# A change to a kernel

A Trainium2 kernel in raw Bass. Each change is traced through the code before it is run; then its result is given, and at the end why.

## The inputs

From the reference program:

~~~python
D_MODEL = 1024
BATCH = 1
SEQ = 256
DEPTH = 2
GRID_W = 64
CTX_LEN = 256
HEAD_DIM = 64
NA_HEADS = 8
NA_WIN_H = 8
NA_WIN_W = 16
GQA_Q_HEADS = 8
GQA_KV_HEADS = 2
GQA_REP = GQA_Q_HEADS // GQA_KV_HEADS
NA_WIDTH = NA_HEADS * HEAD_DIM
GQA_Q_WIDTH = GQA_Q_HEADS * HEAD_DIM
GQA_KV_WIDTH = GQA_KV_HEADS * HEAD_DIM
IN_SIZES = (NA_WIDTH, NA_WIDTH, NA_WIDTH, GQA_Q_WIDTH, GQA_KV_WIDTH, GQA_KV_WIDTH, D_MODEL, D_MODEL)
IN_COLS = sum(IN_SIZES)
IN_SPLITS = tuple(int(v) for v in np.cumsum(IN_SIZES)[:-1])
D_FF = -(-(8 * D_MODEL) // (3 * 256)) * 256
Q_BLOCK = 128
ROPE_THETA = 10000.0
EPS = 1e-6
SCALE = HEAD_DIM ** -0.5
CHUNK = 64
N_HEADS_FOX = 6
N_HEADS_SB = 5
N_HEADS_DSA = 5
W_FOX = N_HEADS_FOX * HEAD_DIM
W_SB = N_HEADS_SB * HEAD_DIM
W_DSA = N_HEADS_DSA * HEAD_DIM
KV_LATENT = 128
N_IDX_HEADS = 4
IDX_DIM = 64
TOPK_MAX = 256
ROPE_THETA_2 = 500000.0
ROPE_DIM = HEAD_DIM // 4
D_FF_2 = 2816
N_BRANCH = 3
_drawn_inputs = setup_inputs
def setup_inputs(seed=0):
    out = dict(first_inputs(seed))
    for name, value in second_inputs(seed + 1).items():
        if name != "x":
            out[name + "_2"] = value
    return out
def setup_inputs(seed=0):
    import zlib
    import numpy as np
    out = dict(_drawn_inputs(seed))
    spreads = {}
    factors = {'norm1': 4.241,
     'na_rpb': 4.119,
     'q_gain': 8.0,
     'k_gain': 7.967,
     'g_ffn1_2': 3.015,
     'g_kv_latent_2': 7.344,
     'g_idx_k_2': 4.015,
     'g_ffn2_2': 4.574,
     'g_final_2': 2.772}
    for name, (base, spread) in spreads.items():
        noise = np.random.default_rng([zlib.crc32(name.encode()), seed]).standard_normal(out[name].shape)
        drawn = base * np.exp(spread * noise) if base else spread * noise
        out[name] = __import__('jax').numpy.asarray(drawn.astype(out[name].dtype))
    for name, factor in factors.items():
        out[name] = (out[name] * factor).astype(out[name].dtype)
    return out
~~~

## The kernel

This version passes the check below. Parts that the changes do not touch are left out, as marked.

~~~python
import itertools
from contextlib import ExitStack
import concourse.bass as bass
import numpy as np
from concourse import mybir
F32 = mybir.dt.float32
F32R = mybir.dt.float32r
ALU = mybir.AluOpType
ACT = mybir.ActivationFunctionType
AX_X = mybir.AxisListType.X
P = 128
S = 256
D = 1024
KC = D // P
DH = 64
DEPTH = 2
# ... lines 17 to 27 left out
RING = 4
SLOT = 2048
SQ = 2 * S
LIN = 3
S_BANKS = (3, 4)
T_BANKS = (5, 6)
V_BANK = 7
MOD_BANK, TURN_BANK = 3, 4
# ... lines 36 to 105 left out
    put("tri", q <= k)
    put("later", p[:, None] >= p[None, :])
    return con
class Fill:
    def __init__(self, bank, room, full, taken):
        self.bank, self.room, self.full, self.taken = bank, room, full, taken
class Piece:
    def __init__(self, n, s, src, length):
        self.n, self.s, self.length = n, s, length
        self.srcs = src if isinstance(src, list) else [(0, length, src)]
        self.slot, self.landed = n % RING, 0
        self.ahead = 0
class Plan:
# ... lines 119 to 125 stand in the diff
    def fill(self, bank, takers=1):
        f = Fill(bank, self.taken[bank], self.full[bank] + 1, self.taken[bank] + takers)
        self.full[bank], self.taken[bank] = f.full, f.taken
# ... lines 129 to 134 stand in the diff
        self.in_slot[p.slot] += 16 * len(p.srcs)
        p.landed = self.in_slot[p.slot]
        self.pieces.append(p)
        if split:
            self.splits.append(p)
        return p
    def count(self, name, n=1):
        self.counts[name] = self.counts.get(name, 0) + n
        return self.counts[name]
    def look_ahead(self):
        done = 0
        for p in self.pieces:
            if p.s is not None:
# ... lines 148 to 150 left out
            if nxt and nxt.s < own + 1 and nxt.n <= p.n + RING - 1:
                done += 1
            p.ahead = done
def hybrid_kernel(nc, xt, vec_d, con_d, tables_d, rpb, w, out):
    with ExitStack() as ctx:
# ... lines 156 to 167 left out
        ring = [sb(f"ring{i}", SLOT) for i in range(RING)]
# ... lines 169 to 173 left out
        logits = sb("logits", 2048)
        prob_t = sb("prob_t", 2048)
# ... lines 176 to 189 left out
        ring_lo = [over(f"ring_lo{i}", SLOT, r_at + 4 * SLOT * i) for i in range(RING)]
        hid_hi, hid_lo = over("hid_hi", FT * S, a_at), over("hid_lo", FT * S, a_at + 4 * FT * S)
        tmp = [prob_t[:, i * SQ:(i + 1) * SQ] for i in range(4)]
        sq = [logits[:, i * SQ:(i + 1) * SQ] for i in range(2)]
        sq_sum = logits[:, 3 * SQ:4 * SQ]
        def merged(b, m):
            a = logits if m % 4 >= 2 else prob_t
# ... lines 197 to 223 left out
        first_mod_in = [arena[:, i * SLOT:(i + 1) * SLOT] for i in range(4)] + [bias_t[:, 0:SLOT], bias_t[:, SLOT:2 * SLOT], tables[:, 0:SLOT], prob_t]
        def normed(st, c):
            return y1[:, c * SQ:(c + 1) * SQ] if st["ahead"] else tmp[c % 4]
# ... lines 227 to 234 left out
        def at_T(a, c, T, o=0, n=None):
# ... lines 236 to 246 left out
        landed = [sem(f"slot{i}_landed") for i in range(RING)]
# ... lines 248 to 253 left out
        piece_begun, w_hi_ready, w_lo_ready = sem("piece_begun"), sem("w_hi_ready"), sem("w_lo_ready")
# ... lines 255 to 272 left out
        plan = Plan()
        add, fill, linear, piece, count = plan.add, plan.fill, plan.linear, plan.piece, plan.count
        feats, last_u, kv_last, units, own, loaded = {}, [None], [None], {}, [], []
        def mod_src(l, j, c):
            return w["mod"][l].rearrange("(u k) p n -> k p u n", k=2)[c // 4][:, 4 * j:4 * j + 4, c % 4 * 512:(c % 4 + 1) * 512]
        def first_src(half, v_, k):
            return w["mod"][0].rearrange("(u k) p n -> k p u n", k=2)[k][:, 2 * v_ + half, :].rearrange("p (u n) -> p u n", u=4)
        def mod_unit(l, j, aside=False, f=None, f2=None):
            f = f or fill(MOD_BANK)
            for c in range(KC):
                m = add("mod", l=l, j=j, c=c, f=f)
                if aside:
                    m.update(p=None, used=count("mod_used", 1 if c < KC - 1 else 0), **loaded[len(own)])
                    own.append(m)
# ... lines 287 to 293 stand in the diff
        def mod_rows(l, units):
            to_sum, to_turn, summed_by = [], [], {}
            def behind():
                for total in to_sum:
                    add("mod_sum", **total)
                turns = [add("mod_turn", l=l, j=t["j"], of=t["f"], f=fill(TURN_BANK)) for t in to_turn]
                to_turn[:] = [t for t in to_sum if t["half"]]
                to_sum.clear()
                return turns
            for j, vecs in units:
                f = fill(MOD_BANK)
                for c in range(KC):
                    behind()
                    half = c // 4
                    m = add("mod_acc", c=c, vecs=vecs, acc=count("mod_acc", 2 * vecs), before=summed_by.get(half if vecs == 1 else 1),
                            **loaded[len(own)])
                    own.append(m)
                    if c % 4 == 3:
                        total = dict(j=j, half=half, vecs=vecs, f=f, acc=m["acc"], sums=None if half else count("mod_sums"))
                        to_sum.append(total)
# ... lines 314 to 318 left out
        def mod_loads(l, js, bufs, after=None, src=mod_src):
            for i in range(KC * len(js)):
                k = len(loaded)
                loaded.append(dict(buf=bufs[k % 2], slot=k % 2, landed=16 * (k // 2 + 1)))
                yield add("mod_load", src=src(l, js[i // KC], i % KC), before=own[k - 2] if k > 1 else None,
                          after=after if i < 2 else None, **loaded[k])
        def some(unit, n):
            for _ in range(n):
                next(unit, None)
        def in_turn(unit, loads, n):
            for _ in range(n):
                next(unit, None)
                next(loads, None)
        def amps(l, which):
            add("amp", l=l, which=which, n=count("amp"))
        def sums(T, two=False):
            return dict(T=T, two=two, added=plan.counts["sq_added"], f=fill(V_BANK), n=count("norm"))
        def spread(T, two=False):
            return dict(f2=fill(T_BANKS[0]), g=fill(T_BANKS[1]) if two else None)
        def half_norm(l, which, s, stride=SQ):
            n = dict(l=l, which=which, s=s, stride=stride, f2=fill(T_BANKS[s]), g=None, base=plan.counts["h"], y=plan.counts.get("norm_y", 0),
# ... lines 340 to 349 left out
        def by_stream(tiles, terms, g, src, l, which, among):
            def tile(p, c, m, s, **kw):
                return add("resid", pieces=[p], tiles=[(c, linear())], T=S, s=s, how="mod", parts=[[(0, at, k) for at, k in terms(m)]],
                           g=g, xd=[None], nxt=[prep(c, S, "stats", s=s)], src=src, **kw)
            last = tiles[-1][0]
            for i, (p, c, m) in enumerate(tiles):
                tile(p, c, m, 0, quiet=i > 0, hold=p is last)
            x = half_norm(l, which, 0)
            add("half_row", n=x)
            for (p, c, m), (mids, first, behind) in zip(tiles, among):
                half_chunks(x, *first)
                tile(p, c, m, 1, quiet=True, mids={at: (what, x) for at, what in mids})
                for what in behind:
                    if isinstance(what, str):
                        add(what, p=last)
# ... lines 365 to 370 left out
            nxt.append(add("ahead_lo", p=None))
            half_chunks(y, 2, 5)
            return x, y, nxt
        def full_norm(T, l, which, ahead=False):
            n = dict(sums(T), **spread(T))
            n = dict(l=l, which=which, base=plan.counts.get("h", 0), y=plan.counts.get("norm_y", 0),
                     nf=plan.counts.get("norm_full", 0), ahead=ahead, **n)
            if ahead:
                return add("norm_row", **n)
            apply_norm(n)
        def apply_norm(n):
            T = n["T"]
            add("apply" if n["ahead"] else "norm", **{k: x for k, x in n.items() if k != "kind"})
# ... lines 384 to 387 left out
        def prep(c, T, kind, g=None, s=None):
# ... lines 389 to 397 left out
        def feat(name, src, chunks, T, length=SLOT, fresh=None, norm=None, l=0):
            p = piece(src, length)
            together = fresh is not None and not norm
            both = [linear() for _ in chunks] if together else []
            for i, c in enumerate(chunks):
                f = both[i] if together else linear()
                feats[name, c] = f
                if norm:
                    norm.update((spread if i else sums)(**norm["of"]))
                add("feat", name=name, p=p, c=c, i=i, n=len(chunks), T=T, f=f, fresh=fresh if i == 0 else None, norm=norm, l=l,
                    tiles=[f] if not together else [] if i else both, stride=S if name[0] == "2" else SQ)
                yield c
        def run_all(*tiles):
            for t in tiles:
                for _ in t:
                    pass
        def tok(name, src, n, length, cols, T, dst, scaled=False, n_out=None):
            ps_ = [piece(src[k], length) for k in range(n)]
            fs = [linear() if n == 1 else fill(3 + t) for t in range(T // P)]
            feats[name, 0] = fs[-1]
            add("tok", pieces=ps_, cols=cols, T=T, dst=dst, fs=fs, scaled=scaled, n=n_out or cols)
        def gate_up(src, i, T, fresh=None, norm=None, scaled=False):
            p = piece(src, SLOT)
            a = linear()
            if norm:
                norm.update(sums(**norm["of"]))
            u = linear()
            if norm:
                norm.update(spread(**norm["of"]))
# ... lines 427 to 429 left out
        def resid(srcs, tiles, T, how, parts, g=None, nxt=None):
            pieces, tiles = [piece(s, n) for s, n in srcs], [(c, linear()) for c in tiles]
            xd = [count("x_done") if how == "half" else None for _ in tiles]
            add("resid", pieces=pieces, tiles=tiles, T=T, how=how, parts=parts, g=g, xd=xd,
                nxt=[prep(c, T, *nxt) if nxt else None for c, _ in tiles])
        def attention(pairs):
            steps = []
            for p in pairs:
                p["steps"] = []
                for t in range(2):
                    a = count("step") - 1
                    p["steps"].append(dict(p=p, t=t, a=a, nk=P if p["causal"] and t == 0 else p["nk"],
# ... lines 442 to 444 left out
        def att(g, n=1):
            for _ in range(n):
                steps, i = g["steps"], g["i"]
                if i >= len(steps) + 4:
                    return
                for c, args in g["split"]:
                    add("y_split", args=args, n=count("y"), after=c["V"], pad=c.get("pad"))
                g["split"] = []
                g["i"] += 1
                if i < len(steps):
                    steps[i]["S"] = [fill(S_BANKS[h]) for h in range(steps[i]["p"]["heads"])]
                if 3 <= i < len(steps) + 3 and steps[i - 3]["t"] == 1:
                    p = steps[i - 3]["p"]
                    p["V"] = fill(V_BANK)
                    if p["done"]:
                        g["split"].append((p, p["done"]))
                if 2 <= i < len(steps) + 2:
                    steps[i - 2]["T"] = [fill(T_BANKS[h]) for h in range(steps[i - 2]["p"]["heads"])]
                if i < len(steps) + 3:
                    add("att", steps=steps, i=i)
        def rope(chunks, block, need=()):
            add("rope", block=block, chunks=[(b, a, low, fill(T_BANKS[i % 2]), count("rope")) for i, (b, a, low) in enumerate(chunks)],
                need=need, tb=turned_by if block == 1 else turned_by2)
        def head_norm(chunks, sel, root, low=(0,) * 6):
            return dict(chunks=chunks, sel=sel, root=root, low=low, T=chunks[0][2], n=count("hnorm"), sq=[count("hsquares") for _ in chunks])
# ... lines 470 to 472 left out
        def head_sums(hn):
            hn["f"] = fill(T_BANKS[0])
            add("head_sums", hn=hn)
        def head_spread(hn, *which):
            for i in which:
                hn["last"] = fill(T_BANKS[i % 2])
                add("head_spread", hn=hn, i=i, f=hn["last"])
        def first_tiles(f):
            n = dict(sq=count("squares", KC), f=fill(V_BANK), f2=fill(T_BANKS[0]), T=SQ, two=False, n=count("norm"), ahead=True)
            tiles = [(piece(f[i], SLOT), [linear(), linear() if i == 0 else fill(T_BANKS[1])]) for i in range(2)]
            order = [(i, half) for half in range(2) for i in range(2)]
            n.update(y=0, y_taken=n["f2"], h=0)
# ... lines 485 to 487 left out
            banks = [[fill(b) for b in (MOD_BANK, TURN_BANK)] for _ in range(2)]
            turned = [fill(V_BANK) for _ in range(2)]
# ... lines 490 to 494 left out
            def turn(half):
                add("first_turn", half=half, of=banks[half], f=turned[half])
                n["amp", half] = count("amp")
            def split(j):
                i, half = order[j]
                add("first_split", p=tiles[i][0], half=half, j=j)
# ... lines 501 to 503 left out
            def parts(i, *chunks):
                for c in chunks:
                    add("first_part", p=tiles[i][0], fs=tiles[i][1], c=c, j=order.index((i, c // 4)), n=n)
# ... lines 507 to 529 left out
            return banks[1][1], tiles
        def first_tiles_out(tiles):
            for i, (p, fs) in enumerate(tiles):
                if i:
                    add("ahead", p=p)
                for k, f in enumerate(fs):
                    feats["naq", 2 * i + k] = f
                    add("first_out", c=2 * i + k, f=f)
        def first_block(l):
            last = l == DEPTH - 1
            T = S if last else SQ
            f = w["w_in"][l]
            if l == 0:
                turned, first = first_tiles(f)
# ... lines 544 to 547 left out
            q = [feat("gq", f[4 + i], [2 * i, 2 * i + 1], T, fresh=fresh - KC if last and i == 0 else None) for i in range(2)]
            k = feat("gk", f[6].rearrange("p (k n) -> p k n", k=KC)[:, :, DH:DH + P], [0], SQ, length=KC * P, fresh=fresh if last else None)
            nq = [feat("naq", f[i], [2 * i, 2 * i + 1], T) for i in range(2)] if last else []
            nk = [feat("nak", f[2 + i], [2 * i, 2 * i + 1], SQ) for i in range(2)]
# ... lines 552 to 554 left out
            def na_pair(i, q0, k0, nk):
                return dict(q=naq[:, i * 512 + q0:i * 512 + q0 + S], k=nak[:, i * 512 + k0:i * 512 + k0 + nk], nk=nk, heads=2,
                            v=lambda c, h: nav[:, (k0 // P + c) * 512 + (2 * i + h) * DH:(k0 // P + c) * 512 + (2 * i + h + 1) * DH],
                            y=y1[:, i * 512 + q0:i * 512 + q0 + S], causal=False, after=(feats["nav", 0],), na=8 * (l + 1),
                            bias=(lambda h, t: (2 * i + h) * 512 + t * S) if k0 == 0 else None, wide=True, done=ready(i, q0))
            def gq_pair(i, q0, k0, nk):
                g = i // 2
                return dict(q=gq[:, i * 512 + q0:i * 512 + q0 + S], k=gk, key_at=lambda h: (0 if h == g else SQ) + k0, nk=nk, heads=2,
                            v=lambda c, h: gv[:, (k0 // P + c) * P + g * DH:(k0 // P + c) * P + (g + 1) * DH],
                            y=y1[:, (4 + i) * 512 + q0:(4 + i) * 512 + q0 + S], causal=False, bias=None, done=ready(4 + i, q0),
                            after=(feats["gv", 0],), rope=plan.counts["rope"], swapped=2 * l + 2)
            def ready(c, q0):
                return None if T == SQ and q0 == 0 else (y1[:, c * SQ:c * SQ + T], y1_hi(c, T), y1_lo[:, c * SQ:c * SQ + T])
            def values():
                run_all(feat("gvf", w["w_gv"][l][0], [0], SQ, length=KC * P))
                yield
# ... lines 571 to 577 stand in the diff
                    for c in t:
# ... lines 579 to 596 stand in the diff
                for t in [k] + q:
# ... lines 598 to 636 stand in the diff
                    a["p"] = plan.items[-1]["p"]
                plan.items[-1].update(mids={18: ("sums", ny), 30: ("spread", ny)}, odd=nx["odd"])
                next(q[0])
                half_chunks(ny, 5, KC + 2)
                run_all(*q)
                for _ in k:
                    plan.items[-1]["odd"] = ny["odd"]
                add("na_bias", l=1, n=1, after=plan.items[-1]["f"])
                hn = head_norm(norm_chunks(), "sum_heads", hroot)
                head_squares(hn, 0, 1)
                run_all(nq[0])
                head_squares(hn, 2, 3)
                run_all(nq[1])
                head_squares(hn, 4)
                run_all(nk[0])
                head_sums(hn)
                run_all(nk[1])
                head_spread(hn, 0, 1, 2)
                vals = values()
                next(vals)
                head_spread(hn, 3, 4)
                tok("nav", w["w_nav"][l], 2, SLOT, 512, SQ, nav)
                next(vals)
                rope(ropes, 1, need=(hn["last"],))
                add("keys_swap", n=plan.counts["rope"] - 4)
                g = attention([na_pair(i, 0, 0, SQ) for i in range(4)] + [gq_pair(i, 0, 0, SQ) for i in range(4)])
            while g["i"] < len(g["steps"]) + 4:
                att(g)
                next(gates, None)
            run_all(gates)
            amps(l, 1)
            for u in range(4):
                pp = piece(w["pab"][l][u], SLOT)
                prods = [[linear() for b in range(2)] for m in range(2)]
# ... lines 671 to 673 left out
            if l == 0:
                mods = units[1, 0] = mod_rows(1, ((0, 2), (1, 1), (2, 1)))
                units[1] = mod_loads(1, range(3), (bias_t[:, 0:SLOT], bias_t[:, SLOT:2 * SLOT]), src=mod_half)
                some(units[1], 2)
            src = (h_hi, h_lo, SQ, "mg", plan.counts["mg"] - KC)
            for u in range(4 if last else 2):
                resid([(w["wo"][l][u], SLOT)], (2 * u, 2 * u + 1), T, "mod",
                      [[(0, (k * 2 + m) * P, k) for k in range(KC)] for m in range(2)], (l, 16), ("stats", None, 0 if last else None))
                plan.items[-1].update(src=src)
            if last:
# ... lines 684 to 694 left out
            for half in range(2):
                for i in range(FT // 2):
# ... lines 697 to 702 left out
                    in_turn(mods, units[1], 1 if i else 0)
                add("hidden", T=T, n=plan.counts["hid"], i=FT // 2 - 1, prev=last_u[0])
                down = w["ffn_out"][l]
                for c in range(6 if half else KC):
# ... lines 707 to 710 left out
                    in_turn(mods, units[1], 1 if half else 0)
# ... lines 712 to 716 left out
        def ffn(w_in, w_out, how, g, nxt, fresh=None, norm=None, odd=None):
            for i in range(FT):
# ... lines 719 to 721 left out
                if i == 0 and norm and norm["of"].get("two"):
# ... lines 723 to 728 left out
        def defer(two=False):
            return dict(of=dict(T=S, two=two))
        def second_block(l):
# ... lines 732 to 737 left out
            def chunks(i, **kw):
# ... lines 739 to 741 left out
                return feat(f"2f{l}", src, list(pair), S, **kw)
            def fc(c):
                return feats[f"2f{l}", c]
            def index(t):
                add("index", t=t, after=plan.counts["rope"], twice=plan.counts["key_twice"], fs=[fill(T_BANKS[h % 2]) for h in range(4)],
                    n=[count("relu") for _ in range(4)])
            foxes = []
            def fox(*hs):
                for h in hs:
                    foxes.append(fill(T_BANKS[h % 2]))
                    add("fox_bias", h=h, f=foxes[-1], ls=plan.counts["fox_ls"])
            zs = []
            def stick_z(*hs):
                for h in hs:
                    zs.append(fill(S_BANKS[h % 2]))
                    add("stick_z", h=h, f=zs[-1], n=5 * l + h, after=fc(10))
            accs = []
            def stick_acc(*hs):
                for h in hs:
                    accs.append(fill(T_BANKS[h % 2]))
                    add("stick_acc", h=h, f=accs[-1], n=5 * l + h)
            run_all(chunks(0, fresh=plan.counts["h"], norm=defer()), chunks(1))
# ... lines 764 to 769 left out
            next(t)
            head_sums(hn)
            run_all(t)
            add("fox_ls", l=l, after=feats[f"vb{l}", 0], n=count("fox_ls"))
            t = chunks(3)
            next(t)
            head_spread(hn, 0, 1)
            run_all(t)
            kv = [fill(b) for b in (T_BANKS[0], T_BANKS[1], V_BANK)]
            add("kvup", l=l, fs=kv, need=hn["last"])
            kv_last[0] = kv[-1]
            t = chunks(4)
            next(t)
            rope([(feat2, KX * S, DH), (feat2, QI * S, 0), (feat2, (QI + 1) * S, 0)], 2, need=(hn["last"],))
            add("key_twice", n=plan.counts["rope"] - 2, k=count("key_twice"))
            run_all(t)
            rope([(feat2, 12 * S, 0), (feat2, 13 * S, 0), (feat2, QX * S, DH), (kc2, 0, 0)], 2, need=(fc(QX), kv[0]))
            run_all(feat(f"2f{l}", [(0, P, cols(5, 0, P))], [10], S, length=KC * P))
            index(0)
            t = chunks(5)
            next(t)
# ... lines 791 to 793 left out
            run_all(t)
# ... lines 795 to 797 left out
            next(t)
            add("index_round")
            stick_z(4)
            run_all(t)
            add("index_round")
            t = chunks(7)
            next(t)
            add("stick_ln", n=5 * l, zs=zs)
            run_all(t)
# ... lines 807 to 810 left out
            for _ in range(4):
# ... lines 812 to 815 left out
            def stick_pv(i):
                sv[i] = fill(V_BANK)
# ... lines 818 to 822 left out
            def fox_pair(i):
                return dict(q=feat2[:, i * S:(i + 1) * S], k=feat2[:, (3 + i) * S:(4 + i) * S], nk=S, heads=2, after=(feats[f"va{l}", 0], fc(5)),
                            v=lambda c, h: va2[:, c * 384 + (2 * i + h) * DH:c * 384 + (2 * i + h + 1) * DH], own=foxes, done=y2_of(i),
                            y=y2[:, i * S:(i + 1) * S], causal=True, bias=lambda h, t: (2 * i + h) * 512 + t * S, wide=False)
            def dsa_pair(i):
                return dict(q=feat2[:, (12, 13, QX)[i] * S:((12, 13, QX)[i] + 1) * S], k=kc2, low=DH if i == 2 else 0, nk=S, heads=2 if i < 2 else 1, after=(kv[-1],),
# ... lines 829 to 832 left out
            for u in range(12):
                for c in feat(f"2g{l}", f[9 + u], [2 * u, 2 * u + 1], S):
# ... lines 835 to 847 left out
                    elif c % 3:
                        if c < 6:
                            stick_split(c - 4)
                        att(g)
                    elif c == 6:
                        stick_split(2)
            att(g, 16)
            ydone = plan.counts["y"]
            for m in range(KC):
                p = piece(w["up"][l][m], 9 * P)
                add("merge2", m=m, p=p, fs=[linear() for _ in range(3)], y=ydone, mg=count("mg"), part=count("mg_part"),
# ... lines 859 to 876 left out
        def _(sp):
# ... lines 878 to 887 left out
            for p in plan.pieces:
# ... lines 889 to 891 left out
                if p.n >= RING:
                    sp.wait_ge(piece_begun, p.n - RING + 2)
                for a, n, src in p.srcs:
                    dst = ring[p.slot][:, 0:p.length]
# ... lines 896 to 905 left out
        def _(pe):
# ... lines 907 to 919 left out
            def product(fs, n, groups, fresh=None, need=None, at_col=0, mids={}, more=False, hold=False, odd=None):
                for f in fs:
                    room(f)
                left = [3 * sum(len(terms) for _, terms in groups)] * len(fs)
                first, at_mm = left[0], 0
                for p, terms in groups:
# ... lines 926 to 931 left out
                    for wpart, part, (at, hi, lo, rows, c), k in order:
                        h = 1 if not by_chunk or at[k] + P > p.length // 2 else 0
# ... lines 934 to 946 left out
                        mm = pe.matmul(ps[fs[k].bank][:, at_col:at_col + n], (hi_w if wpart == "hi" else lo_w)[0:rows, at[k]:at[k] + P],
                                       hi if part == "hi" else lo, start=left[k] == first, stop=left[k] == 1)
                        left[k] -= 1
                        if left[k] or more:
# ... lines 951 to 969 left out
            def pe_spread(n):
                nt = n["T"] // P
                pe.wait_ge(rstd_ready, n["n"])
                for f, o in ((n["f2"], n.get("s", 0) * 2), (n["g"], nt)):
# ... lines 974 to 1008 left out
            def pe_first_turn(st):
# ... lines 1010 to 1012 left out
                for v_, of in enumerate(st["of"]):
                    taken(of)
# ... lines 1015 to 1018 left out
            def pe_first_part(st):
# ... lines 1020 to 1023 left out
                for wpart, part in (("hi", "hi"), ("lo", "hi"), ("hi", "lo")):
# ... lines 1025 to 1029 left out
                    for k, f in enumerate(fs):
# ... lines 1031 to 1066 left out
            def pe_mod_turn(st):
                f = st["f"]
                taken(st["of"])
# ... lines 1070 to 1080 left out
            def pe_feat(st):
                if st["tiles"]:
                    product(st["tiles"], st["T"], from_h(st["p"], [(st["i"] + k) * P for k in range(len(st["tiles"]))], st["T"],
# ... lines 1084 to 1086 left out
            def pe_gate_up(st):
                if "streams" in st:
                    for s, n in enumerate(st["streams"]):
# ... lines 1090 to 1095 left out
                for i, f in enumerate((st["a"], st["u"])):
# ... lines 1097 to 1099 left out
            def pe_tok(st):
                T, cols, n = st["T"], st["cols"], len(st["pieces"])
                per = KC // n
                for j, p in enumerate(st["pieces"]):
                    pe.wait_ge(w_hi_ready, 2 * p.s + 2)
                    pe.wait_ge(w_lo_ready, 2 * p.s + 2)
                    for t, f in enumerate(st["fs"]):
# ... lines 1107 to 1117 left out
            def pe_head_sums(st):
# ... lines 1119 to 1121 left out
                for i, (_, _, T, _, _) in enumerate(hn["chunks"]):
# ... lines 1123 to 1126 left out
            def pe_head_spread(st):
                hn, f, i = st["hn"], st["f"], st["i"]
                pe.wait_ge(hrecips, hn["n"])
                if not spread_seen:
                    spread_seen.append(1)
# ... lines 1132 to 1136 left out
            def pe_rope(st):
                pe.wait_ge(s_tables, 16 * st["block"])
                taken(*st["need"])
                for buf, at, low, f, _ in st["chunks"]:
# ... lines 1141 to 1143 left out
            def pe_att(st):
                steps, at = st["steps"], st["i"]
                def scores(i):
# ... lines 1147 to 1154 left out
                    for h, f in enumerate(sp_["S"]):
# ... lines 1156 to 1158 left out
                        pe.matmul(ps[f.bank][:, 0:sp_["nk"]], p["q"][a, t * P:(t + 1) * P], p["k"][a, k0:k0 + sp_["nk"]],
                                  start=True, stop=True).then_inc(psum_full[f.bank], 1)
                def turn(i):
                    sp_ = steps[i]
                    a = sp_["a"]
                    for h, f in enumerate(sp_["T"]):
                        pe.wait_ge(probs_r, 2 * a + h + 1)
                        room(f)
                        for c in range(sp_["nk"] // P):
                            o = (a % 2) * 1024 + h * 512 + c * P
                            mm = pe.transpose(ps[f.bank][:, c * P:(c + 1) * P], logits[:, o:o + P], ident)
                        mm.then_inc(psum_full[f.bank], 1)
                def values(i):
# ... lines 1172 to 1176 left out
                    n = p["nk"] // P
# ... lines 1178 to 1180 left out
                    for c, o, e, start, stop in runs:
                        for h in range(p["heads"]):
                            mm = pe.matmul(ps[f.bank][DH * h:DH * h + DH, o:e], p["v"](c, h),
                                           prob_t[:, h * 1024 + c * S + o:h * 1024 + c * S + e], start=start, stop=stop,
# ... lines 1185 to 1200 left out
            def pe_merge2(st):
                at = 0
                for b, f in enumerate(st["fs"]):
# ... lines 1204 to 1206 left out
                    for c in range(3 * b, 3 * b + 3):
                        terms.append(([c * P], y2_hi[:, c * S:(c + 1) * S], y2_lo[:, c * S:(c + 1) * S], P, c))
                    product([f], S, [(st["p"], terms)])
            def pe_resid(st):
                hi, lo, stride, ready, base = st["src"]
                tiles, parts = [[f] for _, f in st["tiles"]], [[[x] for x in p] for p in st["parts"]]
                first = st["tiles"][0][0] == 0
                if first and len(tiles) == 2:
                    tiles, parts = [tiles[0] + tiles[1]], [list(zip(*st["parts"]))]
                for m, fs in enumerate(tiles):
                    o = (st.get("s") or 0) * S
                    groups = [(p, [([x[1] for x in xs], at_T(hi, k, stride, o, st["T"]), at_T(lo, k, stride, o, st["T"]), P, k)
                                   for xs in parts[m] for i, _, k in xs[:1] if i == j]) for j, p in enumerate(st["pieces"])]
                    product(fs, st["T"], groups, mids=st.get("mids", {}), hold=st.get("hold", False), need=(mg_ready if ready == "mg" else hid_ready, base) if first and m == 0 else None)
            def pe_kvup(st):
# ... lines 1222 to 1227 left out
                for t, f in enumerate((b, c)):
# ... lines 1229 to 1238 left out
            def pe_index(st):
# ... lines 1240 to 1242 left out
                nk = (t + 1) * P
                for h, f in enumerate(st["fs"]):
# ... lines 1245 to 1247 left out
                    pe.matmul(ps[f.bank][:, 0:nk], feat2[a, o:o + P], feat2[a, (KX if h % 2 else KI) * S:][:, 0:nk], start=True, stop=True)\
# ... lines 1249 to 1258 left out
            def pe_stick_acc(st):
# ... lines 1260 to 1262 left out
                m = prob_t[:, h * 384:(h + 1) * 384]
# ... lines 1264 to 1267 left out
            def pe_stick_pv(st):
                f = st["f"]
                room(f)
                for h in range(2 * st["i"], min(2 * st["i"] + 2, 5)):
                    pe.wait_ge(z_a, st["n"] + h + 1)
                    o = ps[f.bank][DH * (h % 2):DH * (h % 2) + DH, :]
                    z = logits[:, h * 384:(h + 1) * 384]
# ... lines 1275 to 1279 left out
            do = dict(first_norm=pe_first_norm, first_mod=pe_first_mod, first_turn=pe_first_turn, first_part=pe_first_part,
                      half_row=pe_half_row, norm=pe_norm, norm_row=pe_norm, end=pe_norm, mod=pe_mod, mod_sum=pe_mod_sum, gv=pe_gv, mod_turn=pe_mod_turn, feat=pe_feat, gate_up=pe_gate_up, tok=pe_tok,
                      head_sums=pe_head_sums, head_spread=pe_head_spread, rope=pe_rope, att=pe_att, merge1=pe_merge1,
# ... lines 1283 to 1288 left out
        def _(act):
# ... lines 1290 to 1298 left out
            def ahead(p):
                while split[0] < p.ahead:
# ... lines 1301 to 1305 left out
                    n = q.length // 2
# ... lines 1307 to 1340 left out
            def act_first_rows(st):
# ... lines 1342 to 1345 left out
                else:
                    taken(n["f2"])
# ... lines 1348 to 1370 left out
            def act_half_chunk(st):
                n, c = st["n"], st["k"]
                l, which, s = n["l"], n["which"], n["s"]
                if c < KC:
                    if c < KC - 1:
                        act.wait_ge(norm_y, n["y"] + c + 1)
                    else:
                        taken(n["f2"])
# ... lines 1379 to 1385 left out
            def act_apply(st):
# ... lines 1387 to 1391 left out
                for c in range(KC):
                    if c < KC - 1:
                        act.wait_ge(norm_y, st["y"] + c + 1)
                    else:
                        taken(st["f2"])
                    if st["ahead"]:
# ... lines 1398 to 1405 left out
            def act_feat(st):
                ahead(st["p"])
# ... lines 1408 to 1412 left out
                dst = gates1(st["l"], c) if st["name"] == "gate" else at_T(
# ... lines 1414 to 1417 left out
            def act_tok(st):
                for p in st["pieces"]:
                    ahead(p)
                for t, f in enumerate(st["fs"]):
# ... lines 1422 to 1424 left out
            def act_ahead(st):
                ahead(st["p"])
# ... lines 1427 to 1434 left out
            def act_gate_up(st):
                ahead(st["p"])
# ... lines 1437 to 1450 left out
            def act_resid(st):
                for p in () if st.get("quiet") else st["pieces"]:
                    ahead(p)
                for d, n, (_, f) in zip(st["nxt"], st["xd"], st["tiles"]):
# ... lines 1455 to 1460 left out
            def act_head_squares(st):
                hn, i = st["hn"], st["i"]
                buf, at, T, _, f = hn["chunks"][i]
# ... lines 1464 to 1471 left out
            def act_keys_swap(st):
                act.wait_ge(rope_ready, st["n"])
                for to, of in ((0, DH), (DH, 0)):
                    act.activation(gk[to:to + DH, SQ:2 * SQ], gk[of:of + DH, 0:SQ], ACT.Copy).then_inc(keys_swapped, 1)
            def act_att(st):
                steps, at = st["steps"], st["i"]
                def exps(i):
                    sp_ = steps[i]
                    a = sp_["a"]
                    for h, f in enumerate(sp_["S"]):
                        taken(f)
                        o = (a % 2) * 2 + h
                        lg = logits[:, (a % 2) * 1024 + h * 512:(a % 2) * 1024 + h * 512 + sp_["nk"]]
                        act.activation(lg, lg, ACT.Exp, scale=-1.0, bias=stat[:, o:o + 1], accum_out=stat[:, 4 + o:5 + o])\
                            .then_inc(exp_r, 1)
                def copy_turned(i):
                    sp_ = steps[i]
                    f, n, t = sp_["T"][0], sp_["nk"] // P, sp_["t"]
                    full(f)
                    act.activation(prob_t[:, 0:1024].rearrange("p (c q) -> p c q", q=S)[:, 0:n, t * P:(t + 1) * P],
# ... lines 1492 to 1504 left out
            def act_y_split(st):
                y, hi, _ = st["args"]
# ... lines 1507 to 1510 left out
            def act_merge1(st):
# ... lines 1512 to 1519 left out
                ahead(st["pp"])
# ... lines 1521 to 1525 left out
            def act_merge2(st):
# ... lines 1527 to 1536 left out
                ahead(st["p"])
# ... lines 1538 to 1555 left out
            def act_index(st):
                nk = (st["t"] + 1) * P
                for f, n in zip(st["fs"], st["n"]):
# ... lines 1559 to 1561 left out
                    act.activation(relu_t[:, n % 2 * S:n % 2 * S + nk], ps[f.bank][:, 0:nk], ACT.Relu).then_inc(psum_taken[f.bank], 1)
            def act_stick_z(st):
                h, n = st["h"], st["n"]
                z, wb = logits[:, h * 384:(h + 1) * 384], prob_t[:, h * 384:(h + 1) * 384]
# ... lines 1566 to 1569 left out
            def act_stick_ln(st):
                for h in range(5):
                    act.wait_ge(z_exp, st["n"] + h + 1)
                    wb = prob_t[:, h * 384:(h + 1) * 384]
                    act.activation(wb, wb, ACT.Ln, bias=ones[:, 0:1]).then_inc(z_ln, 1)
            def act_stick_acc(st):
                h = st["h"]
                taken(st["f"])
                z = logits[:, h * 384:(h + 1) * 384]
# ... lines 1579 to 1586 left out
            do = dict(first_squares=act_first_squares, first_norm=act_first_norm, first_split=act_first_split, first_rows=act_first_rows, first_out=act_first_out,
                      half_row=act_half_row, half_chunk=act_half_chunk, norm=act_norm, norm_row=act_norm_row, apply=act_apply, gv=act_gv, ahead=act_ahead, ahead_hi=act_ahead, feat=act_feat, tok=act_tok, gate_up=act_gate_up,
                      hidden=act_hidden, resid=act_resid, head_squares=act_head_squares, head_sums=act_head_sums, keys_swap=act_keys_swap, att=act_att,
# ... lines 1590 to 1595 left out
        def _(pool):
# ... lines 1597 to 1689 left out
        def _(dve):
# ... lines 1691 to 1699 left out
            def ahead(p, keep=0):
# ... lines 1701 to 1894 left out
                    dve.tensor_tensor(at_T(h_lo, c, st["T"]), normed(st, c), plain(at_T(h_hi, c, st["T"])), ALU.subtract)\
                        .then_inc(h_lo_ready, 1)
            def dve_feat(st):
# ... lines 1898 to 1903 left out
                gate = st["name"][1] == "g"
# ... lines 1905 to 1948 left out
                for c, f in st["tiles"]:
# ... lines 1950 to 1976 left out
            def dve_head_spread(st):
                f = st["f"]
                buf, at, T, gain, _ = st["hn"]["chunks"][st["i"]]
# ... lines 1980 to 1995 left out
            def dve_att(st):
# ... lines 1997 to 2003 left out
                def softmax_in(i):
                    sp_ = steps[i]
                    p, t, a, nk = sp_["p"], sp_["t"], sp_["a"], sp_["nk"]
# ... lines 2007 to 2108 left out
            def dve_index(st):
                t = st["t"]
                nk = (t + 1) * P
# ... lines 2112 to 2172 left out
def layout(inputs):
# ... lines 2174 to 2196 left out
    def second_in(m):
        c = {n: m[:, at2[i]:at2[i + 1]] for i, n in enumerate(parts2)}
        feat = pairs(np.concatenate([c["q_a"], c["k_a"], pad(c["q_b"], 1, 384), pad(c["k_b"], 1, 384),
# ... lines 2200 to 2267 left out
~~~

## The check

Each version is built for the chip and then run in the instruction-level simulator with its race detector on. The run must end, and the outputs must be finite and agree with the reference within bounds. A version can fail by a data race, a semaphore race, a deadlock, NaN or inf, wrong values, a read of memory that it has not written, or a refusal by the build. The simulator fills memory that was never written with NaN and refuses most reads of bytes that still belong to an earlier tile.

## Change 1, to the kernel above

~~~diff
--- before.py
+++ after.py
@@ -119,7 +119,7 @@
     def __init__(self):
         self.items, self.pieces, self.splits = [], [], []
         self.full, self.taken, self.lin, self.counts = [0] * 8, [0] * 8, 0, {}
-        self.in_slot = [0] * RING
+        self.in_slot, self.held = [0] * RING, None
     def add(self, kind, **kw):
         self.items.append(dict(kind=kind, **kw))
         return self.items[-1]
@@ -129,6 +129,8 @@
         return f
     def linear(self):
         self.lin += 1
+        if (self.lin - 1) % LIN == self.held:
+            self.lin += 1
         return self.fill((self.lin - 1) % LIN)
     def piece(self, src, length, split=True):
         p = Piece(len(self.pieces), len(self.splits) if split else None, src, length)
@@ -287,7 +289,7 @@
                 else:
                     m.update(p=piece(mod_src(l, j, c), SLOT, False))
                 yield m
-            add("mod_turn", l=l, j=j, of=f, f=f2 or fill(TURN_BANK))
+            add("mod_turn", l=l, j=j, of=f, f=f2 or linear())
         def mod_half(l, j, c):
             n, h, k = 4 * j + c // 4 * 2, c % 4 // 2, c % 2 * 2 * 512
             return w["mod"][l].rearrange("(n h) p m -> h p n m", h=2)[h][:, n:n + 2, k:k + 1024]
@@ -571,7 +573,7 @@
                 feats["gv", 0] = fill(V_BANK)
                 yield add("gv", f=feats["gv", 0], after=feats["gvf", 0])
             gate_tiles = []
-            for u in range(8):
+            for u in range(8) if last else (6, 7, 0, 1, 2, 3, 4, 5):
                 gate_tiles.append(feat("gate", f[7 + u], [2 * u, 2 * u + 1], T, l=l))
             def gate():
                 for t in gate_tiles:
@@ -579,18 +581,12 @@
                         yield c
             gates = gate()
             if l == 0:
-                unit, loads = mod_unit(0, 1, True), mod_loads(0, (1,), (logits, prob_t), turned)
-                some(loads, 2)
                 first_tiles_out(first)
-                in_turn(unit, loads, 2)
-                for t in nk:
-                    for i, _ in enumerate(t):
-                        in_turn(unit, loads, 1 + i)
+                run_all(*nk)
                 add("tables", n=1, after=feats["nak", 0])
                 add("na_bias", l=0, n=0, after=feats["nak", 0])
                 vals = values()
                 next(vals)
-                some(unit, 1)
                 tok("nav", w["w_nav"][l], 2, SLOT, 512, SQ, nav)
                 next(vals)
                 g = attention([na_pair(i, 0, 0, SQ) for i in range(4)] + [na_pair(i, S, S, S) for i in range(4)])
@@ -598,39 +594,55 @@
                     for _ in t:
                         att(g)
                 hn = head_norm(norm_chunks(), "sum_heads", hroot)
-                unit = mod_unit(0, 2, f=linear(), f2=linear())
+                def mods(unit, last=False):
+                    some(unit, 2)
+                    if last:
+                        plan.held = None
+                        some(unit, 1)
+                def held_unit(j):
+                    f = linear()
+                    plan.held = f.bank
+                    return mod_unit(0, j, f=f)
+                unit = held_unit(1)
                 head_squares(hn, 0, 1, 2, 3)
                 att(g)
-                some(unit, 1)
+                mods(unit)
                 head_squares(hn, 4)
                 att(g)
-                some(unit, 1)
+                mods(unit)
                 head_sums(hn)
                 att(g)
-                some(unit, 1)
+                mods(unit)
                 att(g)
-                some(unit, 1)
+                mods(unit, True)
                 head_spread(hn, 0, 1, 2)
                 att(g)
-                some(unit, 1)
+                unit = held_unit(2)
+                next(gates)
                 head_spread(hn, 3, 4)
                 att(g)
-                some(unit, 1)
+                mods(unit)
+                att(g)
+                next(gates)
                 rope(ropes[:3], 1, need=(hn["last"],))
                 add("keys_swap", n=plan.counts["rope"] - 2)
                 att(g)
-                some(unit, 1)
+                mods(unit)
                 rope(ropes[3:], 1, need=(hn["last"],))
                 att(g)
-                some(unit, 1)
-                add("ahead", p=plan.pieces[-1])
-                last_mod = unit
+                next(gates)
+                att(g)
+                mods(unit)
+                att(g)
+                next(gates)
                 g2 = attention([gq_pair(i, 0, 0, SQ) for i in range(4)] + [gq_pair(i, S, S, S) for i in range(4)])
                 g["steps"] += g2["steps"]
                 att(g)
-                some(last_mod, 1)
-                while g["i"] < 19:
+                mods(unit, True)
+                left, tiles = len(g["steps"]) + 4 - g["i"], 12
+                for i in range(left):
                     att(g)
+                    some(gates, (i + 1) * tiles // left - i * tiles // left)
             else:
                 next(q[0])
                 for a in nxt:
~~~

### Trace

1. Hunks in order.
 - `Plan.__init__` adds `held`.
 - `linear()` skips the held bank among banks 0 to 2.
 - `mod_turn` defaults to `linear()` instead of bank 4.
 - Layer 0 creates gate tiles in the order 6, 7, 0..5.
 - The aside unit 1 (loads into `logits` and `prob_t`) is removed.
 - Units 1 and 2 both go through the weight ring (`piece(mod_src(l, j, c), SLOT, False)`) with a held accumulator bank. Gate chunks sit between the halves of unit 2, and the remaining gate chunks are spread over the attention tail. `add("ahead", p=plan.pieces[-1])` is dropped.

2. Can `linear()` give out the held bank? With LIN = 3, take lin = 3k when `held_unit` runs. `f` gets bank 0, and held = 0. The next call makes lin 3k+2, bank 1; then bank 2. The following call gives index 0, equal to held, so lin goes up once more and bank 1 is returned. Banks 1 and 2 alternate. In the printed lines banks 0 to 2 are reached only through `linear()`, so no other fill enters the accumulator's bank while it is open. Closed by the skip line.

3. Is the unit consumed exactly? `mod_unit` yields after each of KC = 8 chunks, and a ninth `next` adds `mod_turn`. Each unit has four `mods` calls: 2+2+2+2, with one more on the last, which makes 9. `plan.held = None` is set before that ninth step, so `mod_turn`'s `linear()` may return the accumulator's own bank. `pe_mod_turn` begins with `taken(st["of"])`, so the accumulator has been evacuated before its bank is written again. This closes.

4. Does `attention` get its steps in time? The first group has 8 pairs × 2 = 16 steps. The loop over `[k] + q` calls `att` 1+2+2 = 5 times. The calls from `head_squares` to the last `next(gates)` number 11, so `i` is 16 when `g["steps"] += g2["steps"]` runs. The next `att` fills `steps[16]`, which then exists. After that one call, left = 32+4−17 = 19 and 12 gate chunks remain (16−4). The sum of `(i+1)*12//19 - i*12//19` over 19 trips is 12. All gates are used.

5. Do the `loaded` and `own` lists stay aligned? Unit 1 no longer adds 8 entries to either, so `loaded[len(own)]` in `mod_rows` still matches; `landed=16 * (k // 2 + 1)` counts from zero consistently. The first two loads into `bias_t` now have `before=None`, where they used to have `own[6]` and `own[7]`. Which engine issues `mod_load`, and what else it waits on, stands in left-out lines; no verdict is drawn from this.

6. Ring use, with real numbers. Call tile 6's piece N. `next(gates)` runs `p = piece(src, SLOT)` and the first `feat`, then suspends at `yield c`. The second chunk of the same piece is emitted only by the next `next(gates)`. Planned PE order in the printed lines is:
 - feat chunk 12 (piece N);
 - `mods(unit)`: mod pieces N+1 and N+2;
 - feat chunk 13 (piece N again);
 - `mods(unit)`: N+3 and N+4;
 - feat chunk 14 (piece N+5), mods N+6 and N+7;
 - feat chunk 15 (piece N+5 again), then mods N+8 and N+9.

7. When may slot N % 4 be refilled? The load into it is piece N+4. The SP queue does `if p.n >= RING: sp.wait_ge(piece_begun, p.n - RING + 2)`, so with p.n = N+4 the threshold is N+2. If pieces begin in numeric order, that count is reached when pieces 0..N+1 have begun. Piece N+1 is the first mod piece, and it begins before chunk 13 reads piece N. The threshold thus encodes that piece N is finished once N+1 starts. This rule was sound for an order in which a piece is used up before its successor begins; the new order breaks it.

8. Does the old code ever return to a piece after a later one has begun? `feat` tiles there were split only by items that take no ring piece, such as `att`, `head_sums`, `rope` and aside mods (`p` not allocated, data in `logits`/`prob_t`). Old unit 2 took its pieces with no half-used `feat` around it. `by_stream` does revisit pieces, and it passes `hold=p is last` down to `product(..., hold=st.get("hold", False))`, which looks like a delay of the begun mark until the second pass. The added code passes no such argument from `mod_unit` or `feat`.

9. Could something else order the N+4 load after chunk 13? The SP loop takes pieces in order, so N+4 comes after N+3, whose threshold is N+1, met when N begins. Neither involves chunk 13. Lines 889 to 891, before that wait, are left out, as are the exact increment in `product` and the `mod` handler on PE. The threshold printed and the `hold` argument both fit an increment at a piece's first matmul. `pe_tok` shows PE waiting on `w_hi_ready`, a producer-side wait, and `landed` covers data arrival; neither protects a later read from an overwrite.

10. Is the storage really shared? `dst = ring[p.slot][:, 0:p.length]` writes SLOT columns of the ring buffer. Whether the high halves are rounded in place is in left-out lines, but the ring's release rule is tied to PE progress and only `ring_lo` shows as a separate overlay, so PE reads of `ring[slot]` are the natural reading. The DMA for N+4 then writes the bytes that chunk 13's matmuls read. The Trainium skill's overview page says engines run independently and are ordered only by semaphores; with N+1 begun, the write may start during the two mod items. The second gate piece, N+5, has the same exposure to load N+9 once N+6 begins.

11. Would it be a deadlock instead? The load of N+4 needs only N+1 begun, N+5 needs N+2, and so on; every threshold is met by earlier PE work. The split look-ahead sees `nxt.n` = N+5 > N+3 and simply does not run ahead for that piece. No cycle is visible.

12. Weighing. Bank holding, unit counts and attention indices close. The ring reuse in steps 6 to 10 does not: piece N's second half is read after the event that frees its slot, so a DMA write and PE reads of one ring slot are unordered. Stale or wrong weights could follow in value, but the race detector is expected to meet it first. The forecast is a data race on the ring slot; the remaining doubt lies in the left-out begun and wait lines.

Verdict before the run: it fails with a data race (chance of passing: 14 in 100).

### Result

The version failed with a data race.

~~~text
RaceCondition: Single-core race (core 0)
READ(ring_lo2_51) without proper synchronization with prior op WRITE(ring2) that updates slot2_landed to 96, but this READ only waited on slot2_landed >= 80. The prior op is SDMA packets on HWDGE queue of SP (qSPDynamicHW) engines 0,1,2,3,4,5,6,7,8,9,10,11,12,13,14,15 (#35 on engine 0).
Prior Instruction I-121 :  SP DMACopy wait:S[piece_begun]>=20 out=[dt.float32@ring2_set:[[2048, 128], [512, 4], [1, 512]]] in=[dt.float32@w_mod_set+4195840:[[2048, 128], [524288, 4], [1, 512]]] queue=qSPDynamicHW mode=Copy oob_is_err=True cce_op=AluOpType.bypass single_packet=False ant_dge_precooked=True  update:S[slot2_landed]+=16
Current Instruction I-1803 :  PE Matmult out=[dt.float32@ps2_set:[[512, 128], [1, 512]]] in=[dt.float32r@h_hi_set:[[4096, 128], [1, 512]], dt.float32r@ring_lo2_51_set+128:[[2048, 128], [1, 128]]] start_tensor_calc=False stop_tensor_calc=False tile_size=(128, 128) tile_position=(0, 0) 
~~~

## Trying a fix

Steps 6, 7 and 10 found it, with N = 18. `piece_begun>=20` belongs to piece 22, the write bringing `slot2_landed` to 96; `w_mod_set+4195840` is unit 2's chunk 3. I-1803 reads gate piece 18 at column 128, landed at 80. Both gate chunks must precede piece 19.

~~~diff
--- before.py
+++ after.py
@@ -622,7 +622,7 @@
                 head_spread(hn, 3, 4)
                 att(g)
-                mods(unit)
                 att(g)
                 next(gates)
+                mods(unit)
                 rope(ropes[:3], 1, need=(hn["last"],))
                 add("keys_swap", n=plan.counts["rope"] - 2)
@@ -633,7 +633,7 @@
                 next(gates)
                 att(g)
-                mods(unit)
                 att(g)
                 next(gates)
+                mods(unit)
                 g2 = attention([gq_pair(i, 0, 0, SQ) for i in range(4)] + [gq_pair(i, S, S, S) for i in range(4)])
                 g["steps"] += g2["steps"]
~~~

Chunks 12 and 13 now precede piece 19, and chunks 14 and 15 precede the mod pieces after piece 23, so every piece is used up before its successor begins. Unit 2 still receives 2+2+2+3 steps, and the attention and gate counts stay the same. The remaining risk is a second fault hidden behind the first: the first `bias_t` loads now carry neither `before` nor `after`, and their handler is left out. A pass is somewhat more likely than not. Chance of passing: 64 in 100.

The patched version failed with a data race.

~~~text
RaceCondition: Single-core race (core 0)
READ(arena) without proper synchronization with prior op WRITE(arena) which is Activation instruction #225, but this READ is only synchronized with Activation instructions through #223.
Prior Instruction I-20332 : ACT Activation wait:S[psum2_full]>=11 out=[dt.float32@arena_set+8192:[[13824, 128], [1, 512]]] in=[dt.float32@ps2_set:[[512, 128], [1, 512]], 0, 1, 0] func=ActivationFunctionType.Copy  update:S[psum2_taken]++1
Current Instruction I-20346 : ACT Activation out=[dt.float32@arena_set+8192:[[13824, 128], [1, 512]]] in=[dt.float32@arena_set+8192:[[13824, 128], [1, 512]], 0, 1, 0] func=ActivationFunctionType.Sigmoid  update:S[sigmoid_ready]++1
~~~

### A second try, on top of the first

The race on slot 2 is gone and a second one, which it hid, now shows. Counting `linear()` calls in the printed order, `psum2_full>=11` in I-20332 is likely gate chunk 10. The change's pacing emits it on trip 17 of 19, behind attention index 34, and chunk 11 behind index 35. No `exps` run from index 32 on, so little comes back to show ACT that its copy #225 landed; I-20346, likely a merge sigmoid, knows only #223. The old loop put chunk 10 behind index 29, with later `exps` round trips, and ended on chunk 15, likely merged last. The pacing expression, combined with the order 6, 7, 0 to 5, set it off. Restoring the old start at index 19 puts chunks 0 to 11 behind indices 19 to 30; another tile order would risk unseen arena overlays.

~~~diff
--- before.py
+++ after.py
@@ -640,8 +640,6 @@
                 att(g)
                 mods(unit, True)
-                left, tiles = len(g["steps"]) + 4 - g["i"], 12
-                for i in range(left):
+                while g["i"] < 19:
                     att(g)
-                    some(gates, (i + 1) * tiles // left - i * tiles // left)
             else:
                 next(q[0])
~~~

The common loop emits the twelve remaining chunks behind indices 19 to 30, where the passing version emitted the same chunks. The `exps` of step 31 follow chunk 11, and the waits that depend on them should cover both late copies before the sigmoids. Tiles 6 and 7, the held bank and the ring order stay. The merge handler's waits are left out, and the unguarded `bias_t` loads come later, so a third fault remains possible. Chance of passing: 64 in 100.

The patched version passed the check.

The run confirms both faults gone in simulation; the patched version was not run on a chip. The first patch cures the ring fault, leaving mods no place between a tile's chunks. The second patch gives up the spread over the tail: indices 31 to 35 carry no gate. It adds no wait of its own and relies on those of the attention steps that follow the copies. "Trip 17 of 19" is false: `(i + 1) * 12 // 19` first reaches 11 at `i` = 17, the 18th trip. That cause guessed at left-out merge waits. The pass shows that the order 6, 7, 0 to 5 without the spread does not bring the second race.

## Why change 1 failed

By `sp.wait_ge(piece_begun, p.n - RING + 2)` the slot of piece N may be refilled once `piece_begun` reaches N + 2, so every read of piece N must come before its successor is counted as begun. Before the change only items that take no ring piece stood between these chunks. A run on a chip could give wrong values: the Trainium skill's overview page says engines are ordered only by semaphores, and here a DMA may overwrite weights before PE reads them.

The second fault has its own rule: a ScalarE read of what ScalarE wrote needs a wait that leads back to that write, or an explicit drain between the two; queue order did not satisfy the race detector. Before the change, later attention steps stood between the copies of chunks 10 and 11 and any merge. That this supplied the wait fits both runs, but the waits themselves are in left-out lines.

The trace in hindsight. The forecast was right for the first fault. Steps 6 and 7 decided it: the recorded threshold and reader are theirs.

Step 10 is false in "only `ring_lo` shows as a separate overlay" and in taking "PE reads of `ring[slot]`" for the conflicting access. The read is of `ring_lo2`, and the message shows that it shares bytes with `ring2`.

Step 9's increment at a piece's first matmul was a guess over left-out lines; the recorded race fits it. The second exposure in step 10, piece N+5 against load N+9, was not reported. The patched version lacks it, since chunks 14 and 15 are both emitted before the next mod piece.

Step 4 counts the gates of the tail but not how late the last ones come, so the second fault stayed unseen.

To carry over. When ring-loading work is interleaved with a generator that yields halfway through a ring piece, compare the refill threshold with the piece's last read: a count of begun pieces frees a slot safely only if the last read of the old piece is ordered before the count reaches that threshold. When work is also moved later, look again for the wait that orders its result before its reader, on the same engine too.
